# A change to a kernel

A Trainium2 kernel in raw Bass. Each change is traced through the code before it is run; then its result is given, and at the end why.

## The inputs

From the reference program:

~~~python
D_MODEL = 1024
BATCH = 1
SEQ = 1024
DEPTH = 1
DEC_BATCH = 8
DEC_SEQ = 8
PAST_LEN = 1024
PAGE_SIZE = 128
M_HEADS = 4
M_DQK = 128
M_DV = D_MODEL // M_HEADS
M_CHUNK = 64
A_HEADS = 16
A_KV = 4
A_HD = D_MODEL // A_HEADS
A_GROUP = A_HEADS // A_KV
WINDOW = 128
WIN_CACHE = min(WINDOW, PAST_LEN)
D_FF = 4 * D_MODEL
EPS = 1e-6
F_BIAS = 3.0
_SIZES = (M_HEADS * M_DQK, M_HEADS * M_DQK, M_HEADS * M_DV, M_HEADS * M_DV, M_HEADS, M_HEADS,
          A_HEADS * A_HD, A_KV * A_HD, A_KV * A_HD, D_MODEL, D_MODEL)
D_IN = 2 * M_HEADS * M_DQK + 2 * M_HEADS * M_DV + 2 * M_HEADS + A_HEADS * A_HD + 2 * A_KV * A_HD + 2 * D_MODEL
kernel_name = 'hybrid_mlstm_swa_sink_decoder_step'
_drawn_inputs = setup_inputs
def setup_inputs(seed: int = 0) -> dict:
    key = jax.random.key(seed)
    ks = jax.random.split(key, 20)
    nrm = lambda k, shape, scale: jax.random.normal(k, shape, jnp.float32) * scale
    b_i = nrm(ks[9], (DEPTH, M_HEADS), 0.1)
    b_f = F_BIAS + nrm(ks[10], (DEPTH, M_HEADS), 0.5)
    return {
        'x_prompt': nrm(ks[0], (BATCH, SEQ, D_MODEL), 1.0),
        'x_sample': nrm(ks[1], (DEC_BATCH, DEC_SEQ, D_MODEL), 1.0),
        'state_C': nrm(ks[2], (DEPTH, DEC_BATCH, M_HEADS, M_DQK, M_DV), 0.3),
        'state_n': nrm(ks[3], (DEPTH, DEC_BATCH, M_HEADS, M_DQK), 1.0),
        'state_m': jax.random.uniform(ks[4], (DEPTH, DEC_BATCH, M_HEADS), jnp.float32, -1.0, 1.0),
        'cache_k': nrm(ks[5], (DEPTH, DEC_BATCH, WIN_CACHE, A_KV, A_HD), 1.0),
        'cache_v': nrm(ks[6], (DEPTH, DEC_BATCH, WIN_CACHE, A_KV, A_HD), 1.0),
        'norm_attn': 1.0 + nrm(ks[7], (DEPTH, D_MODEL), 0.02),
        'w_in': nrm(ks[8], (DEPTH, D_MODEL, D_IN), D_MODEL ** -0.5),
        'b_gate': jnp.concatenate([b_i, b_f], axis=-1),
        'mlstm_norm': 1.0 + nrm(ks[11], (DEPTH, M_HEADS * M_DV), 0.02),
        'sinks': nrm(ks[12], (DEPTH, A_HEADS), 0.5),
        'w_out': nrm(ks[13], (DEPTH, D_MODEL, D_MODEL), D_MODEL ** -0.5),
        'norm_mlp': 1.0 + nrm(ks[14], (DEPTH, D_MODEL), 0.02),
        'w_up': nrm(ks[15], (DEPTH, D_MODEL, D_FF), D_MODEL ** -0.5),
        'w_down': nrm(ks[16], (DEPTH, D_FF, D_MODEL), D_FF ** -0.5),
        'norm_final': 1.0 + nrm(ks[17], (D_MODEL,), 0.02),
    }
def setup_inputs(seed=0):
    import zlib
    import numpy as np
    out = dict(_drawn_inputs(seed))
    spreads = {}
    factors = {'mlstm_norm': 21.572, 'sinks': 200.0, 'norm_mlp': 9.047, 'norm_final': 23.528}
    for name, (base, spread) in spreads.items():
        noise = np.random.default_rng([zlib.crc32(name.encode()), seed]).standard_normal(out[name].shape)
        drawn = base * np.exp(spread * noise) if base else spread * noise
        out[name] = __import__('jax').numpy.asarray(drawn.astype(out[name].dtype))
    for name, factor in factors.items():
        out[name] = (out[name] * factor).astype(out[name].dtype)
    return out
~~~

## The kernel

This version passes the check below. Parts that the changes do not touch are left out, as marked.

~~~python
from contextlib import ExitStack
import concourse.bass as bass
from concourse import mybir
F32 = mybir.dt.float32
F32R = mybir.dt.float32r
I32 = mybir.dt.int32
ALU = mybir.AluOpType
ACT = mybir.ActivationFunctionType
P = 128
D = 1024
SEQ = 1024
NSEQ = 8
DSEQ = 8
T = SEQ + NSEQ * DSEQ
NT = (T + P - 1) // P
KT = D // P
# ... lines 17 to 25 left out
EPS = 1e-6
# ... lines 27 to 33 left out
C_AK = C_AQ + D
C_AV = C_AK + NKV * HD
C_GA = C_AV + NKV * HD
C_GB = C_GA + D
# ... lines 38 to 40 left out
QK_SCALE = float(DK) ** -0.5
ATT_SCALE = float(HD) ** -0.5
NG = FF // WCOLS
def rows_of(i):
    return P if i < NT - 1 else T - P * (NT - 1)
# ... lines 46 to 52 left out
    return out
BLOCKS = block_list()
NPROJ = len(BLOCKS) - 4
NATURAL = ("v", "av", "out")
def n_units(b):
    return NT if BLOCKS[b][0] in NATURAL else 2 * len(CHUNKS)
def side_by_side(b, u):
    return b > 0 and BLOCKS[b][0] in ("v", "av") and u == NT - 1
V_ADDS = [b for b in range(NPROJ) if side_by_side(b, NT - 1)]
FIRST_UNIT = [sum(n_units(x) for x in range(b)) for b in range(NPROJ + 1)]
PROJ_UNITS = FIRST_UNIT[NPROJ]
OUT_UNITS = 4 * NT
B_MLP = len(BLOCKS)
RING = 3
SPLIT_AT = 3
WARM = 14
NB = SEQ // P
# ... lines 70 to 75 stand in the diff
UP_ORDER = [(0, 1), (0, 2), (1, 1), (1, 2), (0, 0), (1, 0)]
HT = SEQ // 2
HB = HT // P
HD2 = D // 2
LAST = NG - 1
A11, A12, A22, A21, S1, S2, S3, S4 = 0, 1, 2, 3, 3, 4, 5, 6
B11, B12, B21, B22, T1, T2, T3, T4 = range(8)
PLACE = ["P5 0", "P5 1", "P5 2", "P5 3", "P1 0", "N 0", "P1 1", "N 1", "P1 2", "P7 0", "P7 1", "P1 3", "P7 2", "P7 3",
         "P2 0", "P6 0", "P6 1", "P2 1", "P6 2", "P6 3", "P2 2", "P4 0", "P4 1", "P2 3", "P4 2", "P4 3",
         "P3 0", "P3 1", "P3 2", "P3 3"]
BY_POOL = [x for x in PLACE if x[:2] in ("P1", "P2")]
BY_DVE = [x for x in PLACE if x[:2] not in ("P1", "P2")]
DN_UNITS, DN_READS, DN_COPIES = len(PLACE), len(BY_DVE), len(BY_POOL)
BANKS = 8
LAST_BANKS = (4, 5, 6, 7, 2, 3)
def up_unit_of(g, u):
    return (FIRST_ORDER if isinstance(g, int) and g == 0 else UP_ORDER)[u]
def unit_bank(g, u):
    return (0, 1, 2, 3, 6, 7)[u] if isinstance(g, int) and g == 0 else (6, 7, 0, 1, 2, 3)[u]
def hid_parts(g, u):
# ... lines 96 to 101 left out
    else:
        if c0 < HT:
            out.append((A11 * HT + c0, c0, min(cn, HT - c0)))
        if isinstance(g, int) and g == LAST and c0 + cn > HT:
# ... lines 106 to 108 left out
def tile_of(t):
    return t % NT if t < 2 * NT else DN_ORDER[t % NT]
def units_of(first, last):
    return [(b, u) for b in range(first, last + 1) for u in range(n_units(b))]
def spread(units, slots):
    n, out, at = sum(slots), [], 0
    for k in range(len(slots)):
        upto = -(-len(units) * sum(slots[:k + 1]) // n)
        out.append(units[at:upto])
        at = upto
# ... lines 119 to 121 left out
SAMPLE_AT = ORDER.index(NT - 1)
# ... lines 123 to 127 left out
    out, at = [], 1
# ... lines 129 to 144 left out
def pairs_before(s):
    p, x = divmod(s, NT)
    return p * PAIRS + sum(len(pairs_in(y)) for y in range(x))
# ... lines 148 to 151 left out
ATT_UNITS = [sum(len(x) for x in y) for y in (FILL_P0, FILL_SS, FILL_P1)]
BANK_OF, BANK_BEFORE, _used = [], [], {}
for _n in range(PROJ_UNITS):
    _at = _n - ATT_FIRST
    in_prompt = 0 <= _at < ATT_UNITS[0] or ATT_UNITS[0] + ATT_UNITS[1] <= _at < sum(ATT_UNITS)
# ... lines 157 to 164 left out
def layer_kernel(nc, x_prompt, x_sample, state_C, state_n, state_m, cache_k, cache_v, norm_attn, w_in, b_gate,
# ... lines 166 to 180 left out
    with ctx:
# ... lines 182 to 186 left out
        def sem(name):
            return ctx.enter_context(nc.semaphore(name))
# ... lines 189 to 194 left out
        gain_b = sb("gain_b", [P, D])
# ... lines 196 to 201 left out
        stat = sb("stat", [P, 3, NT])
        rstd = sb("rstd", [P, 3, NT])
        neghalf = sb("neghalf", [P, 2])
# ... lines 205 to 207 left out
        with ExitStack() as s:
            a = scope_alloc(s)
            x2 = a("x2", [P, NT, D])
# ... lines 211 to 219 left out
            with ExitStack() as s2:
                a2 = scope_alloc(s2)
                ybuf = a2("ybuf", [P, 2, D])
                junk2 = a2("junk2", [P, D])
# ... lines 224 to 229 left out
        with ExitStack() as s:
            a = scope_alloc(s)
            xin = a("xin", [P, 3, D])
            xn = a("xn", [P, 2, D])
            junk = a("junk", [P, D])
# ... lines 235 to 307 left out
        gain_in = sem("gain_in")
        const_in = sem("const_in")
        consts = sem("consts")
        norm_sq = sem("norm_sq")
        norm_rs = sem("norm_rs")
# ... lines 313 to 318 left out
        gemm_v = sem("gemm_v")
        free_v = sem("free_v")
# ... lines 321 to 396 left out
        hi_done = sem("hi_done")
        sq_done = sem("sq_done")
        lo_done = sem("lo_done")
        up_lo = sem("up_lo")
        t_f = sem("t_f")
        t_h = sem("t_h")
        t_l = sem("t_l")
        s_f = sem("s_f")
        s_h = sem("s_h")
        s_l = sem("s_l")
        free_c = sem("free_c")
        c_added = sem("c_added")
        joined = sem("joined")
        halves = sem("halves")
        lowered = sem("lowered")
        y_out = [sem(f"y_out{n}") for n in range(2)]
# ... lines 413 to 418 stand in the diff
            return t[:, b % 2, k * n:(k + 1) * n]
        def w_stat(t, b, k, tile):
            return w_view(t, b, k)[:, tile * P:(tile + 1) * P]
        def part_cols(b, half):
            n = BLK if b == 0 else KT * WCOLS
            return slice(0, n) if half is None else slice(half * (n // 2), (half + 1) * (n // 2))
        def mq(p, hh, at):
            return hT[:, p * GRP + hh, at]
        def mk(p, hh, at):
            return hT[:, p * GRP + 2 + hh, at]
        def half_view(n, rows):
            return bank[n][:, :].rearrange("p (k t) -> p k t", t=P)[:, :, 0:rows]
        RAW_DMAS = [{"aq": 4, "mo": 4, "ga": 4, "gb": 4, "out": 2}.get(x[0], 1) for x in BLOCKS]
        RAW_DMAS[0] = 1
        RAW_AT = [16 * sum(RAW_DMAS[b % 2:b + 1:2]) for b in range(B_MLP)]
        RAW_ALL = RAW_AT[-2:]
        def by_group(v):
            return v.rearrange("t (g c) -> t g c", g=GRP)
        def cols(i):
            return slice(i * P, i * P + rows_of(i))
# ... lines 439 to 455 left out
        def made(g, name):
            return g * DN_UNITS + (OUT_UNITS + PLACE.index(name) + 1)
        def read(g, n):
            return g * DN_READS + (OUT_UNITS + n)
# ... lines 460 to 465 left out
        def _(sp):
            def load_block(b):
# ... lines 468 to 478 left out
                elif kind in ("v", "mk", "mq", "av", "ak"):
# ... lines 480 to 482 left out
                elif kind == "out":
# ... lines 484 to 504 left out
            sp.dma_start(gain_b[:, :], norm_attn[0].partition_broadcast(P)).then_inc(gain_in, 16)
# ... lines 506 to 562 left out
            def mlstm(p):
# ... lines 564 to 572 left out
                for x in range(S_PER):
# ... lines 574 to 580 left out
                    elif p:
# ... lines 582 to 605 left out
            def sampled(fills):
# ... lines 607 to 632 left out
                for s in range(NSEQ):
                    at = slice(s * DSEQ, (s + 1) * DSEQ)
# ... lines 635 to 650 left out
            sp.dma_start(gain_b[:, :], norm_mlp[0].partition_broadcast(P)).then_inc(gain_in, 16)
            load_block(NPROJ + 1)
            sp.wait_ge(mg_lo, NT)
            for i in range(NT):
                sp.dma_start(x2[0:rows_of(i), i, :], x_rows(i)).then_inc(x2_in[i], 16)
# ... lines 656 to 659 left out
                             w_up_k[:, :, bass.ds(g * WCOLS, WCOLS)]).then_inc(raw_in[0], 16)
            def dn_dma(g):
                sp.dma_start(raw[:, 1, 0:2 * D].rearrange("p (k c) -> p k c", k=2),
                             w_dn_k[:, bass.ds(2 * g, 2), :]).then_inc(raw_in[1], 16)
            sp.wait_ge(gemm_v, 3 * NT)
            up_dma(0)
            sp.wait_ge(gemm_v, OUT_UNITS)
            dn_dma(0)
            with sp.Fori(1, NG) as g:
                sp.wait_ge(gemm_a, g * UP_UNITS + PROJ_UNITS)
                up_dma(g)
                sp.wait_ge(gemm_v, g * DN_UNITS + OUT_UNITS)
                dn_dma(g)
            sp.wait_ge(c_added, LAST * DN_COPIES)
            sp.dma_start(gain_b[:, :], norm_final.partition_broadcast(P)).then_inc(gain_in, 16)
            sp.wait_ge(free_v, read(LAST, 2))
# ... lines 676 to 686 stand in the diff
            sp.wait_ge(cin_out[1], 2 * 16 * PAIRS)
            sp.wait_ge(out_dma, 16 * (2 * NSEQ + 2 + 2 + 2 * NSEQ))
            sp.wait_ge(y_out[0], 16 * ((NT + 1) // 2 + 1))
            sp.wait_ge(y_out[1], 16 * (NT // 2))
        @block.tensor
        def _(pe):
            def tr(out, in_, rows):
                return nc.tensor.transpose(out, in_, ident[0:rows, 0:rows])
            def norm_transposes(t, src):
                i = t % NT
                rows = rows_of(i)
                pe.wait_ge(norm_xn, t + 1)
                for h in range(2):
                    n = 2 * t + h
                    if n >= 4:
                        pe.wait_ge(norm_lo, n - 3)
# ... lines 703 to 821 left out
            def ml_pair(s, g):
# ... lines 823 to 831 left out
                for half in range(2):
                    rows = slice(32 * half, 32 * half + 32)
# ... lines 834 to 874 left out
            def at_scores(u):
# ... lines 876 to 878 left out
                for g in range(2):
                    for qb in range(2):
                        k0, k1 = (64 * qb if i else P), 192 + 64 * qb
                        for half in range(2):
                            at, q = slice(64 * half, 64 * half + 64), slice(64 * qb, 64 * qb + 64)
# ... lines 884 to 894 left out
            def at_values(pair):
# ... lines 896 to 898 left out
                elif pair:
                    pe.wait_ge(at_o, pair)
                u = 2 * pair + 1
                for kb in range(2):
                    if kb:
                        pe.wait_ge(at_p1, u + 1)
                    elif i:
# ... lines 906 to 921 left out
            def ss_scores(b):
# ... lines 923 to 926 left out
                for kv in range(NKV):
                    p, half = divmod(kv, 2)
                    at = slice(64 * half, 64 * half + 64)
# ... lines 930 to 940 left out
            def ss_values(b):
# ... lines 942 to 945 left out
                for x in range(2):
                    for kv in range(NKV):
                        rows, at = slice(32 * kv, 32 * kv + 32), slice(kv * HD, kv * HD + HD)
# ... lines 949 to 1030 left out
            for cq in range(4):
                b = NPROJ + cq
                pe.wait_ge(w_lo_done, b + 1)
                for i in range(NT):
# ... lines 1035 to 1037 left out
                    if m >= out_ring(m):
                        pe.wait_ge(free_v, m - out_ring(m) + 1)
                    step = 0
                    if i == NT - 1:
# ... lines 1042 to 1048 left out
                        if cq == 3:
                            norm_transposes(NT + i - 2, ybuf)
# ... lines 1051 to 1060 left out
                    if cq == 3 and i >= 2:
                        norm_transposes(NT + i - 2, ybuf)
            def up_unit(g, u):
                tile, c = up_unit_of(g, u)
                c0, cn = CHUNKS[c]
                if not isinstance(g, int) or g:
                    name = PLACE[DN_UNITS - BANKS + u]
                    if name in BY_DVE:
                        pe.wait_ge(free_v, read(g, BY_DVE.index(name) + 1 - DN_READS))
                    else:
                        pe.wait_ge(free_c, g * DN_COPIES + (BY_POOL.index(name) + 1 - DN_COPIES))
# ... lines 1072 to 1083 left out
            def take_bank(g, name):
                m = PLACE.index(name)
# ... lines 1086 to 1088 left out
                elif m < 6:
                    if later:
                        pe.wait_ge(free_v, read(g, BY_DVE.index(PLACE[DN_UNITS - 6 + m]) + 1 - DN_READS))
                elif m < BANKS:
                    pe.wait_ge(free_a, g * UP_UNITS + (PROJ_UNITS + (m - 6 if later else m - 2) + 1))
                elif PLACE[m - BANKS] in BY_DVE:
                    pe.wait_ge(free_v, read(g, BY_DVE.index(PLACE[m - BANKS]) + 1))
                else:
                    pe.wait_ge(free_c, g * DN_COPIES + (BY_POOL.index(PLACE[m - BANKS]) + 1))
# ... lines 1098 to 1105 left out
            def sampled_rows(out, half):
                for k in range(2):
                    for w in (w_hi, w_lo):
                        last = nc.tensor.matmul(out[:, :], smp[:, k, :],
                                                w[:, 1, k * D + half * HD2:k * D + (half + 1) * HD2],
# ... lines 1111 to 1151 left out
            def last_down():
                g = LAST
                pe.wait_ge(w_lo_done, g + (B_MLP + 1))
                pe.wait_ge(lo_done, g * UP_UNITS + 4)
                for n, i in enumerate(DN_ORDER):
                    if n == 1:
                        pe.wait_ge(lo_done, g * UP_UNITS + UP_UNITS)
                    for half in range(2):
                        d = 2 * n + half
                        if d < 2:
                            pe.wait_ge(free_v, read(g, d - 1))
                        elif d < len(LAST_BANKS):
                            pe.wait_ge(free_a, g * UP_UNITS + PROJ_UNITS + (0, 1, 4, 5)[d - 2] + 1)
                        else:
                            pe.wait_ge(free_v, read(g, d - len(LAST_BANKS) + 1))
# ... lines 1167 to 1180 left out
            norm_transposes(2 * NT - 2, ybuf)
            pe.wait_ge(norm_lo, 2 * (NT + 6))
            up_unit(0, 1)
            norm_transposes(2 * NT - 1, ybuf)
# ... lines 1185 to 1188 left out
            with pe.Fori(1, LAST) as g:
                up(g)
                down(g)
            up(LAST)
            last_down()
        @block.scalar
        def _(act):
            chain = [0]
            def link(ins):
                chain[0] += 1
                ins.then_inc(act_chain, 1)
                act.wait_ge(act_chain, chain[0])
            def split(b, half=None):
                act.wait_ge(raw_in[b % 2], RAW_AT[b])
                at = part_cols(b, half)
                nc.scalar.activation(w_hi[:, b % 2, at], raw[:, b % 2, at], ACT.Copy)\
                    .then_inc(w_hi_half if half == 0 else w_hi_done, 1)
            def square(t, src, to):
                rows = rows_of(tile_of(t))
                if t:
                    act.wait_ge(norm_sq, t)
                ins = nc.scalar.activation(to[0:rows, :], src, ACT.Square,
                                           accum_out=stat[0:rows, t // NT, t % NT:t % NT + 1])
                ins.then_inc(norm_sq, 1)
            def round_x(t):
                i = t % NT
                for h in range(2):
# ... lines 1216 to 1219 left out
                    nc.scalar.activation(xT_hi[:, 4 * h:4 * h + 4, cols(i)], half_view(4 + n % 4, rows_of(i)),
                                         ACT.Copy).then_inc(norm_hi, 1)
            def second_half(b, src):
                if V_ADDS.index(b):
                    act.wait_ge(v_added, V_ADDS.index(b))
                return nc.scalar.activation(sig[0:NS, 0, 0:WCOLS], src[NS:P, 0:WCOLS], ACT.Copy)
            def read_unit(b, u):
# ... lines 1227 to 1230 left out
                if kind == "v":
                    r = rows_of(u)
                    off = 8 if b == 0 else 0
                    if b == 0:
                        nc.scalar.activation(gnat[0:r, u, :], src[0:r, 0:8], ACT.Copy)
# ... lines 1236 to 1239 left out
                    ins = nc.scalar.activation(dst, src[0:r, off:off + DV], ACT.Copy)
# ... lines 1241 to 1243 left out
                elif kind == "av":
# ... lines 1245 to 1248 left out
                    ins = nc.scalar.activation(avn[0:r, u, :], src[0:r, 0:WCOLS], ACT.Copy)
# ... lines 1250 to 1252 left out
                elif kind == "ak":
                    tile, (c0, cn) = u // 3, CHUNKS[u % 3]
                    nc.scalar.activation(akT[:, tile, c0:c0 + cn], src[:, 0:cn], ACT.Copy).then_inc(free_a, 1)
                elif kind in ("mk", "mq", "aq"):
# ... lines 1257 to 1265 left out
                    else:
                        dst = (mk if kind == "mk" else mq)(BLOCKS[b][1], tile, slice(c0, c0 + cn))
                    nc.scalar.activation(dst, src[:, 0:cn], ACT.Copy,
                                         scale=QK_SCALE if kind == "mq" else 1.0).then_inc(free_a, 1)
                else:
# ... lines 1271 to 1276 left out
                    nc.scalar.activation(sig[:, m % 2, 0:cn], src[:, 0:cn], ACT.Tanh, scale=0.5).then_inc(free_a, 1)
            def gate_rows_act():
# ... lines 1279 to 1290 left out
                link(nc.scalar.activation(row_t[:, :], row_f[:, :], ACT.Abs))
                link(nc.scalar.activation(row_t[:, :], row_t[:, :], ACT.Exp, scale=-1.0))
                nc.scalar.activation(row_t[:, :], row_t[:, :], ACT.Ln, bias=1.0).then_inc(gate_ln, 1)
            def gate_exps():
                act.wait_ge(gate_arg, 1)
                nc.scalar.activation(row_t[:, :], row_t[:, :], ACT.Exp).then_inc(gate_exp, 1)
                nc.scalar.activation(q4[64:64 + MH, :], row_m[:, :], ACT.Exp, scale=-1.0).then_inc(gate_exp, 1)
# ... lines 1298 to 1302 left out
            def ml_keys(s):
# ... lines 1304 to 1312 left out
                for hh in range(2):
                    ins = nc.scalar.activation(kw[0:n, s % 2, hh, :], bank[4][0:n, hh * P:(hh + 1) * P], ACT.Copy,
                                               scale=nat[0:n, i, 3, 2 * p + hh:2 * p + hh + 1])
                ins.then_inc(ml_kw, 1)
            def ml_second(s):
# ... lines 1318 to 1325 left out
                nc.scalar.activation(hh_b[0:n, s % 2, :, 0, :], by_group(bank[6][0:n, 0:DV]), ACT.Copy,
                                     scale=small[0:n, s % 2, 2:3]).then_inc(ml_h0, 1)
                for hh in range(2):
# ... lines 1329 to 1331 left out
                    ins = nc.scalar.activation(by_group(hjunk[0:n, :]), hh_b[0:n, s % 2, :, hh, :], ACT.Square,
                                               accum_out=small[0:n, s % 2, 4 + hh:5 + hh])
                    ins.then_inc(ml_ss, 1)
            def ml_third(s):
# ... lines 1336 to 1338 left out
                nc.scalar.activation(hT[:, p * GRP:(p + 1) * GRP, cols(i)], half_view(3, n), ACT.Copy)\
# ... lines 1340 to 1366 left out
            def at_exps(u):
# ... lines 1368 to 1371 left out
                for x in range(GRP):
                    g = x % 2
                    ins = nc.scalar.activation(prob[:, u % 2, x, :], score_bank(u, x // 2)[:, g * 256 + P:g * 256 + 256],
                                               ACT.Exp, bias=ast[:, u % 2, 2, x:x + 1], scale=ATT_SCALE,
                                               accum_out=ast[:, u % 2, 4, x:x + 1])
                ins.then_inc(at_e, 1)
            def at_copy(u):
# ... lines 1379 to 1381 left out
                nc.scalar.activation(pT[:, u % 2, 0, :], bank[6][:, :], ACT.Copy).then_inc(at_pc, 1)
            def at_out(pair):
                i, p, _ = at_unit(2 * pair)
                act.wait_ge(at_v, pair + 1)
                nc.scalar.activation(aqT[:, p * GRP:(p + 1) * GRP, cols(i)], half_view(7, P), ACT.Copy).then_inc(at_o, 1)
            def ss_keys(b):
# ... lines 1388 to 1390 left out
                nc.scalar.activation(kcT[:, b % 2, :, :], bank[3][:, 0:256].rearrange("c (p w) -> c p w", p=2),
                                     ACT.Copy).then_inc(sk_e, 1)
            def ss_exps(b):
                act.wait_ge(ss_m, b + 1)
                nc.scalar.activation(sst[:, b % 2, 3:4], sst[:, b % 2, 3:4], ACT.Exp)
                nc.scalar.activation(sprob[:, b % 2, :], sprob[:, b % 2, :], ACT.Exp, bias=sst[:, b % 2, 2:3],
                                     scale=ATT_SCALE, accum_out=sst[:, b % 2, 4:5]).then_inc(ss_e, 1)
            def ss_pT(b):
# ... lines 1399 to 1401 left out
                nc.scalar.activation(spT[:, 0, :], bank[5][:, 0:P], ACT.Copy)
                nc.scalar.activation(spT[0:64, 1, :], bank[5][0:64, P:2 * P], ACT.Copy).then_inc(ss_te, 1)
            def ss_out(b):
                act.wait_ge(ss_ot, b + 1)
                for half in range(2):
                    at = slice(64 * half, 64 * half + 64)
                    src = bank[7][at, 0:P].rearrange("c (p h r) -> c p h r", p=2, h=2)[:, :, half, :]
                    dst = aqT[at, :, SEQ + b * DSEQ:SEQ + (b + 1) * DSEQ]
                    for p in range(2):
                        ins = nc.scalar.activation(dst[:, p * GRP:(p + 1) * GRP, :],
                                                   src[:, p, :].rearrange("c (g t) -> c g t", g=GRP), ACT.Copy)
# ... lines 1413 to 1433 left out
            def sampled_act(fills):
                act.wait_ge(ko_t, 2)
                nc.scalar.activation(kout[:, 0, :], bank[5][:, 0:256], ACT.Copy).then_inc(ko_e, 1)
                nc.scalar.activation(kout[0:64, 1, :], bank[6][0:64, 0:256], ACT.Copy).then_inc(ko_e, 1)
# ... lines 1438 to 1450 left out
            def square_x(i):
                act.wait_ge(x_in[i % 3], 16 * (i // 3 + 1))
                square(i, xin[0:rows_of(i), i % 3, :], junk)
            square_x(0)
            act.wait_ge(raw_first, 32)
            nc.scalar.activation(w_hi[:, 0, part_cols(0, 0)], raw[:, 0, part_cols(0, 0)], ACT.Copy).then_inc(w_first, 1)
# ... lines 1457 to 1459 left out
            nc.scalar.activation(w_hi[:, 0, part_cols(0, 1)], raw[:, 0, part_cols(0, 1)], ACT.Copy).then_inc(w_hi_done, 1)
# ... lines 1461 to 1483 left out
            nc.scalar.activation(xm[:, 0, :, :], hT[:, :, cols(0)], ACT.Copy).then_inc(mg_hi, 1)
            fill([last])
            act.wait_ge(gemm_a, PROJ_UNITS)
            for i in range(1, NT):
# ... lines 1488 to 1492 left out
                nc.scalar.activation(to, hT[:, :, cols(i)], ACT.Copy).then_inc(mg_hi, 1)
# ... lines 1494 to 1496 left out
            def split_mlp(raw_n, slot):
                act.wait_ge(raw_in[slot], raw_n)
                n = KT * WCOLS
                nc.scalar.activation(w_hi[:, slot, 0:n], raw[:, slot, 0:n], ACT.Copy).then_inc(w_hi_done, 1)
            for i in range(NT):
                t = NT + i
                act.wait_ge(free_v, 3 * NT + i + 1)
                square(t, x2[0:rows_of(i), i, :], junk2)
# ... lines 1505 to 1509 left out
            def split_hid(g, u):
                tile, parts, m = hid_parts(g, u)
                c0 = CHUNKS[up_unit_of(g, u)[1]][0]
                for to, at, n in parts:
                    ins = nc.scalar.activation(a_hi[:, to:to + n], relu[:, u % 2, at - c0:at - c0 + n], ACT.Square)
                if m:
                    ins = nc.scalar.activation(smp[:, tile, 0:m], relu[:, u % 2, SEQ - c0:SEQ - c0 + m], ACT.Square)
                ins.then_inc(hi_done, 1)
            def round_sum(g, n):
                act.wait_ge(s_f, g * 4 + (n - S1 + 1))
                nc.scalar.activation(a_hi[:, n * HT:(n + 1) * HT], sf[:, n, :], ACT.Copy).then_inc(s_h, 1)
            def read_up(g):
                sums = not isinstance(g, int) or g < LAST
                for u in range(UP_UNITS):
# ... lines 1524 to 1533 left out
                    if u == 2 and sums:
                        act.wait_ge(t_f, g * 4 + 4)
                        nc.scalar.activation(t_hi[:, :], tf[:, :], ACT.Copy).then_inc(t_h, 1)
# ... lines 1537 to 1541 left out
            def copy_product(g, name):
                e = BY_POOL.index(name)
# ... lines 1544 to 1547 left out
                nc.scalar.activation(gain_b[:, at:at + HD2], bank[PLACE.index(name) % BANKS][:, :],
                                     ACT.Copy).then_inc(free_c, 1)
            def read_down(g):
                round_sum(g, S4)
                copy_product(g, "P1 0")
                copy_product(g, "P1 1")
                copy_product(g, "P1 2")
                copy_product(g, "P1 3")
                split_mlp(g * 16 + (RAW_ALL[0] + 32), 0)
                copy_product(g, "P2 0")
                copy_product(g, "P2 1")
                copy_product(g, "P2 2")
                copy_product(g, "P2 3")
            read_up(0)
            act.wait_ge(norm_xn, 2 * NT)
            read_down(0)
            with act.Fori(1, LAST) as g:
# ... lines 1565 to 1576 stand in the diff
            def link(ins):
                chain[0] += 1
                ins.then_inc(dve_chain, 1)
                dve.wait_ge(dve_chain, chain[0])
            def split(b, half=None):
                if half == 0:
                    dve.wait_ge(w_hi_half, b - 1)
                else:
                    dve.wait_ge(w_hi_done, b + 1)
                at = part_cols(b, half)
                ins = nc.vector.tensor_tensor(w_lo[:, b % 2, at], raw[:, b % 2, at], w_hi[:, b % 2, at].bitcast(F32),
                                              ALU.subtract)
                if half != 0:
                    ins.then_inc(w_lo_done, 1)
            def normalise(t, src, dst, wait_slot):
                i = t % NT
                rows = rows_of(tile_of(t))
                dve.wait_ge(norm_rs, t + 1)
                wait_slot()
                return nc.vector.scalar_tensor_tensor(dst[0:rows, i % 2, :], src, rstd[0:rows, t // NT, i:i + 1],
                                                      gain_b[0:rows, :], ALU.mult, ALU.mult)
            def norm_tile(t, src, dst):
                def slot():
                    if t % NT >= 2:
                        dve.wait_ge(norm_tp, 2 * (t - 1))
                normalise(t, src, dst, slot).then_inc(norm_xn, 1)
# ... lines 1603 to 1611 left out
            def gate_scans():
                dve.wait_ge(gate_ln, 1)
                dve.wait_ge(consts, 3)
                link(nc.vector.scalar_tensor_tensor(row_f[:, :], row_f[:, :], 0.0, row_t[:, :], ALU.min, ALU.subtract))
                nc.vector.tensor_tensor_scan(row_b[:, :], row_r[:, :], row_f[:, :], 0.0, ALU.mult, ALU.add)
                nc.vector.tensor_tensor_scan(row_m[:, 0:SEQ], row_f[:, 0:SEQ], row_i[:, 0:SEQ], 0.0, ALU.add, ALU.max)
                for b in range(NSEQ):
                    at = slice(SEQ + b * DSEQ, SEQ + (b + 1) * DSEQ)
                    ins = nc.vector.tensor_tensor_scan(row_m[:, at], row_f[:, at], row_i[:, at], sm_rows[:, b:b + 1],
                                                       ALU.add, ALU.max)
                link(ins)
                nc.vector.tensor_tensor(q4[0:MH, :], row_i[:, :], row_b[:, :], ALU.subtract)
                link(nc.vector.tensor_tensor(row_x[:, :], row_b[:, :], row_m[:, :], ALU.subtract))
# ... lines 1625 to 1667 left out
            def ml_weigh(s):
# ... lines 1669 to 1672 left out
                nc.vector.tensor_tensor(w, bank[5][0:n, 0:256].rearrange("s (h t) -> s h t", h=2)[:, :, 0:n], w,
                                        ALU.mult).then_inc(ml_sw, 1)
            def ml_norm(s):
                n = rows_of(tile_of_step(s))
                dve.wait_ge(ml_rs, s + 1)
                for hh in range(2):
                    v = hh_b[0:n, s % 2, :, hh, :]
                    ins = nc.vector.tensor_scalar(v, v, small[0:n, s % 2, 6 + hh:7 + hh], None, ALU.mult)
                ins.then_inc(ml_hn, 1)
            def sampled_states(p, g):
                hh, j = divmod(g, 4)
                dve.wait_ge(ml_su, PAIRS * p + g + 1)
                for half in range(2):
                    b = 4 * half + j
                    v = Cin[:, hh, b, :]
                    ins = nc.vector.scalar_tensor_tensor(v, v, dec[:, 2 * p + hh, 8 + b:9 + b], bank[4 + half][:, 0:VA],
                                                         ALU.mult, ALU.add)
                ins.then_inc(ml_sc, 1)
            def ml_second(s):
# ... lines 1692 to 1694 left out
                link(nc.vector.tensor_tensor(small[0:n, s % 2, 2:4], small[0:n, s % 2, 0:2],
# ... lines 1696 to 1699 left out
                nc.vector.tensor_scalar(hh_b[0:n, s % 2, :, 1, :], by_group(bank[7][0:n, 0:DV]), small[0:n, s % 2, 3:4], None,
                                        ALU.mult).then_inc(ml_h1, 1)
                if i < NT - 1:
# ... lines 1703 to 1708 left out
                    for hh in range(2):
                        if i == 0:
                            ins = nc.vector.tensor_copy(Cst[:, p, hh, :], bank[4 + hh][:, 0:VA])
                        else:
                            ins = nc.vector.scalar_tensor_tensor(Cst[:, p, hh, :], Cst[:, p, hh, :],
                                                                 dec[:, 2 * p + hh, i:i + 1], bank[4 + hh][:, 0:VA],
                                                                 ALU.mult, ALU.add)
# ... lines 1716 to 1754 left out
            def at_mask(u):
# ... lines 1756 to 1769 left out
                link(ins)
# ... lines 1771 to 1773 left out
                link(ins)
# ... lines 1775 to 1777 left out
                link(nc.vector.scalar_tensor_tensor(by_half(1), by_half(0), ATT_SCALE, sk, ALU.mult, ALU.max))
                nc.vector.tensor_scalar(st[:, 2, :], st[:, 1, :], -1.0, None, ALU.mult)
                nc.vector.tensor_tensor(by_half(3), sk, by_half(1), ALU.subtract).then_inc(at_m, 1)
            def at_divide(u):
                dve.wait_ge(at_e, u + 1)
                st = ast[:, u % 2]
                link(nc.vector.tensor_tensor(st[:, 5, :], st[:, 4, :], st[:, 3, :], ALU.add))
                link(nc.vector.reciprocal(st[:, 5, :], st[:, 5, :]))
                v = prob[:, u % 2, :, :]
                nc.vector.tensor_tensor(v, v, st[:, 5, :].unsqueeze(2).broadcast_to([P, GRP, P]),
                                        ALU.mult).then_inc(at_p, 1)
            def ss_mask(b):
# ... lines 1790 to 1796 left out
                for x, lo, hi, m in ((0, 0, WIN, 0), (5, WIN, WIN + 64, own)):
                    ins = nc.vector.tensor_tensor_reduce(out=sprob[:, b % 2, lo:hi], in0=bank[4][:, lo:hi],
                                                         in1=smask[:, m:m + hi - lo], scale=1.0, scalar=-BIG,
                                                         op0=ALU.add, op1=ALU.max, accum_out=st[:, x:x + 1])
                link(ins)
                link(nc.vector.tensor_tensor(st[:, 0:1], st[:, 0:1], st[:, 5:6], ALU.max))
                link(nc.vector.scalar_tensor_tensor(st[:, 1:2], st[:, 0:1], ATT_SCALE, sink_s[:, :], ALU.mult, ALU.max))
                nc.vector.tensor_scalar(st[:, 2:3], st[:, 1:2], -1.0, None, ALU.mult)
                nc.vector.tensor_tensor(st[:, 3:4], sink_s[:, :], st[:, 1:2], ALU.subtract).then_inc(ss_m, 1)
            def ss_divide(b):
                dve.wait_ge(ss_e, b + 1)
                st = sst[:, b % 2]
                link(nc.vector.tensor_tensor(st[:, 5:6], st[:, 4:5], st[:, 3:4], ALU.add))
                link(nc.vector.reciprocal(st[:, 5:6], st[:, 5:6]))
                v = sprob[:, b % 2, :]
                nc.vector.tensor_scalar(v, v, st[:, 5:6], None, ALU.mult).then_inc(ss_p, 1)
            def ss_gather(b):
# ... lines 1814 to 1816 left out
                if b == 0:
                    link(nc.vector.memset(o2[:, :], 0.0))
                for kv in range(NKV):
                    at = slice(32 * kv, 32 * kv + 32)
# ... lines 1821 to 1858 left out
            def gated(b, u):
# ... lines 1860 to 1866 left out
                if kind == "mo":
                    link(nc.vector.tensor_scalar(g, g, 1.0, mnorm[:, j:j + 1], ALU.add, ALU.mult))
                    nc.vector.tensor_tensor(h, h, g, ALU.mult).then_inc(sg_use, 1)
                elif kind == "ga":
                    dve.wait_ge(sg_use, m - 5)
                    nc.vector.scalar_tensor_tensor(h, g, 1.0, h, ALU.add, ALU.mult).then_inc(sg_use, 1)
                else:
# ... lines 1874 to 1877 left out
                    link(nc.vector.scalar_tensor_tensor(a, g, 1.0, a, ALU.add, ALU.mult))
                    nc.vector.scalar_tensor_tensor(h, a, 0.5, h, ALU.mult, ALU.add).then_inc(sg_use, 1)
            dve.wait_ge(gain_in, 16)
# ... lines 1881 to 1898 left out
            link(nc.vector.tensor_scalar(mnorm[:, :], mnorm[:, :], 0.25, None, ALU.mult))
# ... lines 1900 to 1923 left out
            def split_mlp(count, slot):
                dve.wait_ge(w_hi_done, count)
                n = KT * WCOLS
                nc.vector.tensor_tensor(w_lo[:, slot, 0:n], raw[:, slot, 0:n], w_hi[:, slot, 0:n].bitcast(F32),
                                        ALU.subtract).then_inc(w_lo_done if slot else up_lo, 1)
            for cq in range(4):
                for i in range(NT):
# ... lines 1931 to 1936 left out
                    if m == 0:
                        nc.vector.memset(x2[NS:P, NT - 1, :], 0.0)
                    dve.wait_ge(gemm_v, m + 1)
                    v = x2[0:r, i, cq // 2 * 512:cq // 2 * 512 + 512]
                    ins = nc.vector.tensor_tensor(v, bank[m % out_ring(m)][0:r, :], v, ALU.add)
                    if i == NT - 1:
                        link(ins)
                        ins = nc.vector.tensor_tensor(v, bank[m % out_ring(m)][NS:P, :], v, ALU.add)
                    ins.then_inc(free_v, 1)
                    if cq < 3:
                        continue
                    if i == 1:
                        dve.wait_ge(gain_in, 32)
                    if i >= 1:
                        norm_tile(NT + i - 1, x2[:, i - 1, :], ybuf)
# ... lines 1952 to 1955 left out
            norm_tile(2 * NT - 1, x2[0:rows_of(NT - 1), NT - 1, :], ybuf)
            rest_x(2 * NT - 2)
            rest_x(2 * NT - 1)
            def rest_sum(n):
                at = slice(n * HT, (n + 1) * HT)
# ... lines 1961 to 1979 left out
            def hidden(g):
                sums = not isinstance(g, int) or g < LAST
                if not sums:
                    dve.wait_ge(c_added, LAST * DN_COPIES - 4)
                    link(nc.vector.tensor_tensor(e6[:, :, :], e6[:, :, :], e1[:, :, :], ALU.add))
                for u in range(UP_UNITS):
# ... lines 1986 to 1988 left out
                    nc.vector.tensor_tensor(hf[:, tile, c0:c0 + cn], relu[:, u % 2, 0:cn], relu[:, u % 2, 0:cn],
                                            ALU.mult).then_inc(sq_done, 1)
# ... lines 1991 to 2030 left out
            def join(u):
                lo, hi = x2[:, HB:2 * HB, 0:HD2], x2[:, HB:2 * HB, HD2:D]
                if u == 0:
                    link(nc.vector.tensor_tensor(hi, hi, e6[:, :, :], ALU.add))
                elif u == 3:
                    nc.vector.tensor_tensor(lo, lo, hi, ALU.add).then_inc(joined, 1)
                elif u == 4:
                    nc.vector.tensor_tensor(e6[:, :, :], e6[:, :, :], e5[:, :, :], ALU.add).then_inc(joined, 1)
            def add(g, name, v, first=False):
                dve.wait_ge(gemm_v, made(g, name))
                src = bank[PLACE.index(name) % BANKS][:, :]
                if first:
                    nc.vector.tensor_copy(v, src).then_inc(free_v, 1)
                else:
                    nc.vector.tensor_tensor(v, src, v, ALU.add).then_inc(free_v, 1)
            def half_of(i, half):
                return x2[:, i, half * HD2:(half + 1) * HD2]
# ... lines 2048 to 2065 left out
            def accumulate(n):
                i = DN_ORDER[n]
                for half in range(2):
                    d = 2 * n + half
                    dve.wait_ge(gemm_v, LAST * DN_UNITS + OUT_UNITS + d + 1)
                    v = half_of(i, half)
                    if i < HB:
                        dve.wait_ge(halves, HB * half + i + 1)
                    nc.vector.tensor_tensor(v, bank[LAST_BANKS[d % len(LAST_BANKS)]][:, :], v, ALU.add).then_inc(free_v, 1)
            def fold():
                dve.wait_ge(folded, 16)
                v = x2[0:NS, NT - 1, :]
                nc.vector.tensor_tensor(v, hf[0:NS, 0, 0:D], v, ALU.add).then_inc(folded_in, 1)
            hidden(0)
            collect(0)
            with dve.Fori(1, LAST) as g:
                hidden(g)
                collect(g)
            hidden(LAST)
            hi = x2[:, HB:2 * HB, HD2:D]
            dve.wait_ge(joined, 1)
            link(nc.vector.tensor_tensor(hi, hi, e5[:, :, :], ALU.add))
            dve.wait_ge(gain_in, 48)
            def final(n):
                i = DN_ORDER[n]
                def slot():
                    if n >= 2:
                        dve.wait_ge(y_out[n % 2], 16 * (n // 2))
# ... lines 2094 to 2115 stand in the diff
        def _(pool):
            chain = [0]
            def link(ins):
                chain[0] += 1
                ins.then_inc(pool_chain, 1)
                pool.wait_ge(pool_chain, chain[0])
            def keep_where(t, pattern, base, ch, op, fill):
                return nc.gpsimd.affine_select(out=t, in_=t, compare_op=op, fill=fill, base=base, pattern=pattern,
                                               channel_multiplier=ch)
            nc.gpsimd.memset(neghalf[:, :], -0.5)
            link(nc.gpsimd.memset(ident[:, :], 0.0))
            keep_where(ident[:, :], [[-1, P]], 0, 1, ALU.not_equal, 1.0).then_inc(consts, 1)
            def rms(t):
                rows = rows_of(tile_of(t))
                pool.wait_ge(norm_sq, t + 1)
                v = rstd[0:rows, t // NT, t % NT:t % NT + 1]
                link(nc.gpsimd.tensor_scalar(v, stat[0:rows, t // NT, t % NT:t % NT + 1], 1.0 / D, EPS,
                                             ALU.mult, ALU.add))
                nc.gpsimd.tensor_tensor(v, v, neghalf[0:rows, 0:1], ALU.pow).then_inc(norm_rs, 1)
            for t in range(NT):
                rms(t)
# ... lines 2137 to 2139 left out
            link(nc.gpsimd.memset(causal[:, :], BIG))
            keep_where(causal[:, :], [[1, P]], 0, -1, ALU.is_ge, -BIG)
            link(keep_where(causal8[:, :], [[1, 64]], 0, -1, ALU.is_ge, -BIG))
            c8 = causal8[:, :].rearrange("s (b t) -> s b t", t=DSEQ)
            keep_where(c8, [[-DSEQ, NSEQ], [0, DSEQ]], 0, 1, ALU.is_ge, -BIG)
            link(keep_where(seq_ind[:, :], [[-DSEQ, NSEQ]], 0, 1, ALU.is_ge, 0.0))
            link(keep_where(seq_ind[:, :], [[DSEQ, NSEQ]], DSEQ - 1, -1, ALU.is_ge, 0.0))
# ... lines 2147 to 2149 left out
            link(nc.gpsimd.memset(row_r[:, :], 1.0))
# ... lines 2151 to 2155 left out
            def ml_query(s):
# ... lines 2157 to 2163 left out
                if i < NT - 1:
                    nc.gpsimd.tensor_tensor(qs[:, s % 2, :, 0:n], hT[:, p * GRP:p * GRP + 2, cols(i)], bc[:, s % 2, 2:4, 0:n],
                                            ALU.mult).then_inc(ml_qs, 1)
                    return
                for hh in range(2):
                    dst = qz[:, hh, :, :].rearrange("c a (j x) -> c a j x", x=40)[:, :, :, 0:DSEQ]
                    ins = nc.gpsimd.tensor_tensor(dst, mq(p, hh, cols(i)).rearrange("c (a j t) -> c a j t", a=2, t=DSEQ),
                                                  bc[:, s % 2, 2 + hh, 0:n].rearrange("c (a j t) -> c a j t", a=2, t=DSEQ),
                                                  ALU.mult)
                ins.then_inc(ml_qs, 1)
            def ml_keys(s):
# ... lines 2175 to 2179 left out
                for hh in range(2):
                    ins = nc.gpsimd.tensor_tensor(kwz[:, hh, :, :],
                                                  kw[0:n, s % 2, hh, :].unsqueeze(1).broadcast_to([n, 4, DK]),
                                                  seq_ind[:, 0:4].unsqueeze(2).broadcast_to([n, 4, DK]),
                                                  ALU.mult)
                ins.then_inc(ml_kz, 1)
            def ml_rms(s):
# ... lines 2187 to 2189 left out
                link(nc.gpsimd.tensor_scalar(v, small[0:n, s % 2, 4:6], 1.0 / DV, EPS, ALU.mult, ALU.add))
                nc.gpsimd.tensor_tensor(v, v, neghalf[0:n, :], ALU.pow).then_inc(ml_rs, 1)
# ... lines 2192 to 2209 left out
            link(nc.gpsimd.memset(smask[0:DSEQ, :], 0.0))
# ... lines 2211 to 2213 left out
            link(keep_where(new, [[-1, MASKW - WIN]], own, 1, ALU.is_ge, -BIG))
            keep_where(new, [[1, MASKW - WIN]], -own, 0, ALU.is_ge, -BIG).then_inc(mask_made, 1)
            nc.gpsimd.memset(nbig[:, :], -BIG).then_inc(consts, 1)
            link(nc.gpsimd.memset(amask[:, :], 1.0))
# ... lines 2218 to 2227 left out
            for t in range(NT, 2 * NT):
                rms(t)
            def add_product(g, name):
                e, q = BY_POOL.index(name), int(name[-1])
                pool.wait_ge(free_c, g * DN_COPIES + (e + 1))
                at = (e % 2) * HD2
                v = e1[:, q, :] if name[:2] == "P1" else x2[:, q, 0:HD2]
                nc.gpsimd.tensor_tensor(v, gain_b[:, at:at + HD2], v, ALU.add).then_inc(c_added, 1)
# ... lines 2236 to 2244 left out
                for q in range(4):
                    add_product(g, f"P2 {q}")
            link(nc.gpsimd.memset(e1[:, :, :], 0.0))
            pool.wait_ge(norm_tp, 4 * NT)
            pool.wait_ge(norm_sq, 2 * NT)
            lo, hi = x2[:, HB:2 * HB, 0:HD2], x2[:, HB:2 * HB, HD2:D]
            nc.gpsimd.tensor_tensor(lo, lo, hi, ALU.subtract).then_inc(lowered, 1)
            step(0)
            with pool.Fori(1, LAST) as g:
                step(g)
            pool.wait_ge(c_added, LAST * DN_COPIES)
            for q in range(HB):
                v = x2[:, q, 0:HD2]
                nc.gpsimd.tensor_tensor(v, v, e1[:, q, :], ALU.add).then_inc(halves, 1)
            pool.wait_ge(joined, 2)
            pool.wait_ge(lo_done, LAST * UP_UNITS + UP_UNITS)
# ... lines 2261 to 2268 stand in the diff
         (1, 1, WIN, NKV, HD), (1, 1, WIN, NKV, HD), (1, NSEQ, MH, DK, DV), (1, NSEQ, MH, DK), (1, NSEQ, MH),
         (1, NSEQ, WIN, NKV, HD), (1, NSEQ, WIN, NKV, HD)]
def kernel(**inputs):
    import numpy as _np
    import concourse.bacc as _bacc
    from concourse import mybir as _mybir
    from concourse.bass_utils import run_bass_kernel_spmd as _run
    nc = _bacc.Bacc("TRN2", target_bir_lowering=False, num_devices=1, dynamic_dma_scratch_size=1024)
    arrays, args = {}, []
    for name in _INS:
        a = _np.ascontiguousarray(inputs[name])
        arrays[f"in_{name}"] = a
        args.append(nc.dram_tensor(f"in_{name}", a.shape, _mybir.dt.from_np(a.dtype), kind="ExternalInput").ap())
    for i, shape in enumerate(_OUTS):
        args.append(nc.dram_tensor(f"out_{i}", shape, _mybir.dt.float32, kind="ExternalOutput").ap())
    layer_kernel(nc, *args)
    r = _run(nc, [arrays], core_ids=[0])
    return tuple(r.results[0][f"out_{i}"] for i in range(len(_OUTS)))
~~~

## The check

Each version is built for the chip and then run in the instruction-level simulator with its race detector on. The run must end, and the outputs must be finite and agree with the reference within bounds. A version can fail by a data race, a semaphore race, a deadlock, NaN or inf, wrong values, a read of memory that it has not written, or a refusal by the build. The simulator fills memory that was never written with NaN and refuses most reads of bytes that still belong to an earlier tile.

## Change 1, to the kernel above

~~~diff
--- before.py
+++ after.py
@@ -70,6 +70,7 @@
 MASKW = WIN + (2 * NSEQ - 1) * DSEQ
 UP_UNITS = 2 * len(CHUNKS)
 LAST_UNITS = 2 * NT
+Y_POOL = (1, 3, 5)
 DN_ORDER = [NT - 1, 0, 4, 1, 5, 2, 6, 3, 7]
 NS = NSEQ * DSEQ
 FIRST_ORDER = [(0, 0), (0, 1), (0, 2), (1, 1), (1, 2), (1, 0)]
@@ -413,6 +414,11 @@
         folded = sem("folded")
         folded_in = sem("folded_in")
         y_rdy = sem("y_rdy")
+        y_scaled = sem("y_scaled")
+        y_pool = sem("y_pool")
+        y_gained = sem("y_gained")
+        y_last = sem("y_last")
+        sq_half = sem("sq_half")
         out_dma = sem("out_dma")
         def w_view(t, b, k):
             n = WCOLS + 8 if b == 0 else WCOLS
@@ -676,11 +682,17 @@
             sp.dma_start(hf[0:NS, 0, 0:D], x2[NS:P, NT - 1, :]).then_inc(folded, 16)
             *sooner, i = DN_ORDER
             for n, t in enumerate(sooner):
-                sp.wait_ge(y_rdy, n + 1)
+                if n in Y_POOL:
+                    sp.wait_ge(y_pool, Y_POOL.index(n) + 1)
+                else:
+                    sp.wait_ge(y_rdy, n + 1 - sum(x < n for x in Y_POOL))
                 sp.dma_start(y_rows(t), ybuf[0:rows_of(t), n % 2, :]).then_inc(y_out[n % 2], 16)
             for half in range(2):
                 at = slice(half * 512, half * 512 + 512)
-                sp.wait_ge(y_rdy, NT + half)
+                if half:
+                    sp.wait_ge(y_last, 1)
+                else:
+                    sp.wait_ge(y_rdy, NT - len(Y_POOL))
                 sp.dma_start(y_rows(i)[:, at], ybuf[:, (NT - 1) % 2, at]).then_inc(y_out[(NT - 1) % 2], 16)
             sp.wait_ge(pc_out, 64)
             sp.wait_ge(cin_out[0], 2 * 16 * PAIRS)
@@ -1565,12 +1577,33 @@
                 read_up(g)
                 read_down(g)
             read_up(LAST)
+            def scale_row(n):
+                i = DN_ORDER[n]
+                act.wait_ge(norm_rs, 2 * NT + n + 1)
+                if n >= 2:
+                    act.wait_ge(y_out[n % 2], 16 * (n // 2))
+                nc.scalar.activation(ybuf[:, n % 2, :], x2[:, i, :], ACT.Copy,
+                                     scale=rstd[:, 2, n:n + 1]).then_inc(y_scaled, 1)
             for n, i in enumerate(DN_ORDER):
                 if i == NT - 1:
                     act.wait_ge(folded_in, 1)
-                else:
+                elif n < NT - 1:
                     act.wait_ge(free_v, read(LAST, 2 * n + 2))
-                square(2 * NT + n, x2[0:rows_of(i), i, :], junk2)
+                if n < NT - 1:
+                    square(2 * NT + n, x2[0:rows_of(i), i, :], junk2)
+                if n - 1 in Y_POOL:
+                    scale_row(n - 1)
+            act.wait_ge(norm_sq, 3 * NT - 1)
+            for half in range(2):
+                at = slice(half * 512, half * 512 + 512)
+                act.wait_ge(free_v, read(LAST, 2 * NT - 1 + half))
+                ins = nc.scalar.activation(junk2[:, at], x2[:, DN_ORDER[-1], at], ACT.Square,
+                                           accum_out=stat[:, 2 * half, NT - 1:NT])
+                ins.then_inc(norm_sq if half else sq_half, 1)
+            act.wait_ge(norm_rs, 3 * NT)
+            act.wait_ge(y_gained, 1)
+            nc.scalar.activation(ybuf[:, (NT - 1) % 2, 512:D], ybuf[:, (NT - 1) % 2, 512:D], ACT.Copy,
+                                 scale=rstd[:, 2, NT - 1:NT]).then_inc(y_last, 1)
         @block.vector
         def _(dve):
             chain = [0]
@@ -2094,22 +2127,20 @@
                 if n < NT - 1:
                     normalise(2 * NT + n, x2[0:rows_of(i), i, :], ybuf, slot).then_inc(y_rdy, 1)
                     return
+                slot()
+                nc.vector.tensor_tensor(ybuf[:, n % 2, 512:D], x2[:, i, 512:D], gain_b[:, 512:D],
+                                        ALU.mult).then_inc(y_gained, 1)
                 dve.wait_ge(norm_rs, 3 * NT)
-                slot()
-                for half in range(2):
-                    at = slice(half * 512, half * 512 + 512)
-                    nc.vector.scalar_tensor_tensor(ybuf[:, n % 2, at], x2[:, i, at], rstd[:, 2, n:n + 1], gain_b[:, at],
-                                                   ALU.mult, ALU.mult).then_inc(y_rdy, 1)
+                nc.vector.scalar_tensor_tensor(ybuf[:, n % 2, 0:512], x2[:, i, 0:512], rstd[:, 2, n:n + 1],
+                                               gain_b[:, 0:512], ALU.mult, ALU.mult).then_inc(y_rdy, 1)
             accumulate(0)
             accumulate(1)
             accumulate(2)
             fold()
-            for n in range(2, NT):
-                if n > 2:
-                    accumulate(n)
-                if n <= 3:
-                    final(n - 2)
-                if n >= 3:
+            final(0)
+            for n in range(3, NT):
+                accumulate(n)
+                if n - 1 not in Y_POOL:
                     final(n - 1)
             final(NT - 1)
         @block.gpsimd
@@ -2261,8 +2292,21 @@
             for q in range(HB):
                 lo = x2[:, q, HD2:D]
                 nc.gpsimd.tensor_tensor(lo, lo, e6[:, q, :], ALU.add).then_inc(halves, 1)
-            for t in range(2 * NT, 3 * NT):
-                rms(t)
+            def scaled_by_gain(n):
+                pool.wait_ge(y_scaled, Y_POOL.index(n) + 1)
+                v = ybuf[:, n % 2, :]
+                nc.gpsimd.tensor_tensor(v, v, gain_b[:, :], ALU.mult).then_inc(y_pool, 1)
+            pool.wait_ge(gain_in, 48)
+            for n in range(NT - 1):
+                rms(2 * NT + n)
+                if n - 1 in Y_POOL:
+                    scaled_by_gain(n - 1)
+            v = rstd[:, 2, NT - 1:NT]
+            pool.wait_ge(sq_half, 1)
+            link(nc.gpsimd.tensor_scalar(v, stat[:, 0, NT - 1:NT], 1.0 / D, EPS, ALU.mult, ALU.add))
+            pool.wait_ge(norm_sq, 3 * NT)
+            link(nc.gpsimd.tensor_scalar(v, stat[:, 2, NT - 1:NT], 1.0 / D, v, ALU.mult, ALU.add))
+            nc.gpsimd.tensor_tensor(v, v, neghalf[:, 0:1], ALU.pow).then_inc(norm_rs, 1)
 _INS = ["x_prompt", "x_sample", "state_C", "state_n", "state_m", "cache_k", "cache_v", "norm_attn", "w_in", "b_gate",
         "mlstm_norm", "sinks", "w_out", "norm_mlp", "w_up", "w_down", "norm_final"]
 _OUTS = [(1, SEQ, D), (NSEQ, DSEQ, D), (1, 1, MH, DK, DV), (1, 1, MH, DK), (1, 1, MH),
~~~

### Trace

1. Hunks, in order.
 - `Y_POOL = (1, 3, 5)`.
 - Five new semaphores: `y_scaled`, `y_pool`, `y_gained`, `y_last`, `sq_half`.
 - SP: output waits are split between `y_pool`, `y_rdy` and `y_last`.
 - ACT: `scale_row` writes `ybuf`. The last square is cut into two halves, with accumulators in `stat[:, 0, 8]` and `stat[:, 2, 8]`. A last in-place scale covers `ybuf[:, 0, 512:D]`.
 - DVE: `final(NT-1)` first multiplies `x2[:, 7, 512:D]` by the gain, then waits for `norm_rs`. `final` is skipped for n in 1, 3, 5.
 - Pool: `scaled_by_gain`, plus a hand-built rms for the last tile.

2. Constants. T = 1088, NT = 9, `rows_of(8)` = 64. `DN_ORDER` = [8, 0, 4, 1, 5, 2, 6, 3, 7], so n = 1, 3, 5 are tiles 0, 1, 2 and n = 8 is tile 7. All of these except tile 8 have 128 rows, so full-partition operands in `scale_row` and the last-tile code are in range.

3. Do the SP counts match? DVE raises `y_rdy` for n = 0, 2, 4, 6, 7, 8. SP waits `n + 1 - sum(...)`: n=0→1, n=2→2, n=4→3, n=6→4, n=7→5, and the last first half 9-3=6. `y_pool` is 1, 2, 3 for n = 1, 3, 5. The second half waits `y_last` 1. Every count equals the matching producer's ordinal.

4. Slot reuse. `scale_row(3)` waits `y_out[1]` >= 16 (DMA n=1). `scale_row(5)` waits 32 (n=1, 3). `final(7)` waits 48 (n=1, 3, 5). `final(8)` waits `y_out[0]` >= 64 (n=0, 2, 4, 6). At each point no later DMA on that semaphore can have been issued, so each full count means landed data. The end totals are 6*16 = 16*(5+1) and 4*16, as SP's closing waits ask.

5. Can the cycle ACT, Pool, SP, DVE lock up?
 - First trip: ACT squares n=0, 1, 2, giving `norm_sq` 2NT+3. `scale_row(1)` waits `norm_rs` 2NT+2, which Pool gives after rms of n=0, 1. Pool then does rms n=2 and waits `y_scaled` 1.
 - Middle trip: `scale_row(3)` follows square 4 and waits `y_out[1]` 16. That needs `y_pool` 1, already raised by Pool after rms 2.
 - Late trip: `scale_row(5)` follows square 6 and needs DMA n=3. That needs `y_pool` 2, raised after rms 4, and SP passing n=2, which needs `final(2)` after `accumulate(3)`. DVE reaches it.
 - Last: `final(7)` needs square 7. ACT does that after `scale_row(5)`, with `free_v` at read 16, before `accumulate(8)`.
 No circular wait appears.

6. Last square. `accumulate(8)` handles d = 16 and 17, so `free_v` reaches read(LAST, 17) and read(LAST, 18). ACT waits `2*NT - 1 + half` = 17, 18, matching column halves 0:512 and 512:1024. `act.wait_ge(norm_sq, 3 * NT - 1)` covers the previous write of `junk2`: eight squares bring 2NT to 2NT+8 = 26 = 3NT-1. The two halves write disjoint `junk2` columns.

7. Last rms. Pool makes v = s0/D + EPS, linked, then v = s1/D + v, linked, then the power. `sq_half` 1 and `norm_sq` 27 come before the reads. The old content of `stat[:, 0, 8]` was consumed by Pool's first-phase `rms(8)`, and ACT's `norm_rs` waits follow that. The sum is the full mean of squares plus EPS. The value is right and the rows are initialised.

8. Pool and gain. `pool.wait_ge(gain_in, 48)` stands before the first read of the final gain in `gain_b`. `scaled_by_gain` reads `ybuf` after `y_scaled`, and SP reads it after `y_pool`. These handovers are covered.

9. ACT's final scale. It waits `norm_rs` 27 and `y_gained` 1, then scales columns 512:D of slot 0 in place. DVE meanwhile writes columns 0:512. The regions are disjoint.

10. DVE end. The removed order in `final(8)` was `dve.wait_ge(norm_rs, 3 * NT)` before any read of `x2[:, 7]`. That wait implied ACT's square, which waited `free_v` for both halves of `accumulate(8)`. The new order puts `nc.vector.tensor_tensor(ybuf[:, n % 2, 512:D], x2[:, i, 512:D], gain_b[:, 512:D], ...)` ahead of it. Which wait now orders this read after the write of the same bytes by `accumulate(8)`, half 1?
 - `final(7)` waits `norm_rs` 2NT+8 = 26. This comes from square 7, which waited only read(LAST, 16); half 1 of `accumulate(8)` raises read(LAST, 18).
 - `final(7)` waits `y_out[1]` 48, whose newest source is DMA n=5, from Pool and ACT work on tile 2.
 - `final(8)`'s `slot()` waits `y_out[0]` 64, whose newest source is DMA n=6, from `final(6)`. That is issued before `accumulate(8)`.
 None reaches the increment to read(LAST, 18). The two instructions share the DVE queue, with only `final(7)`'s `scalar_tensor_tensor` between them.

11. Does queue order suffice? The Trainium skill's VectorE page says the drain does not make a same-engine read after write safe, and that such a dependence is treated as needing a semaphore. It also measured that one intervening DVE op removes the stale data on silicon. So real values would probably be right, while the ordering formally lacks a semaphore.

12. How does the passing code treat this? DVE dependences are closed by `link`, for instance in `at_divide` and after `link(nc.vector.tensor_scalar(g, g, 1.0, ...))`. More telling, before `link(nc.vector.tensor_tensor(hi, hi, e5...))` DVE waits on its own increment with `dve.wait_ge(joined, 1)`. That increment comes at u == 3, with further DVE instructions in between. The printed code thus does not count intervening instructions as order. The new multiply has no such wait.

13. Other DVE reads. `final(0)`, `final(2)`, `final(4)`, `final(6)` and `final(7)` read `x2` after `norm_rs`, which follows ACT's `free_v` wait for that tile. The later first-half operation in `final(8)` is behind `norm_rs` 27. Only the early multiply is exposed.

14. Weighing. Counts, slots, values and liveness close. One fault stands: the read of `x2[:, 7, 512:D]` by the `y_gained` multiply is not ordered after `accumulate(8)`'s write. It holds on every schedule, since no wait carries the order. A race detector that follows semaphores should report it. The remaining doubt is whether the detector accepts the intervening instruction as order. The forecast is a data race.

Verdict before the run: it fails with a data race (chance of passing: 23 in 100).

### Result

The version failed with a data race.

~~~text
RaceCondition: Single-core race (core 0)
READ(x2) without proper synchronization with prior op WRITE(x2) which is DVE instruction #1747, but this READ is only synchronized with DVE instructions through #1745.
Prior Instruction I-11926 : DVE TensorTensor wait:S[gemm_v]>=504 out=[dt.float32@x2_set+7680:[[9216, 128], [1, 512]]] in=[dt.float32@bank3_set:[[512, 128], [1, 512]], dt.float32@x2_set+7680:[[9216, 128], [1, 512]]] op=AluOpType.add  update:S[free_v]++1
Current Instruction I-11931 : DVE TensorTensor wait:S[y_out0]>=64 out=[dt.float32@ybuf_set+512:[[2048, 128], [1, 512]]] in=[dt.float32@x2_set+7680:[[9216, 128], [1, 512]], dt.float32@gain_b_set+512:[[1024, 128], [1, 512]]] op=AluOpType.mult  update:S[y_gained]++1
~~~

## Trying a fix

Step 10 found this fault: write #1747 (I-11926, `gemm_v` >= 504, `bank3`) is half 1 of `accumulate(8)`; I-11931 is the `y_gained` multiply, ordered through #1745 only. The repair must wait for write #1747's own `free_v` increment, read(LAST, 18), before that multiply.

~~~diff
--- before.py
+++ after.py
@@ -2129,4 +2129,5 @@
                     return
                 slot()
+                dve.wait_ge(free_v, read(LAST, 2 * NT))
                 nc.vector.tensor_tensor(ybuf[:, n % 2, 512:D], x2[:, i, 512:D], gain_b[:, 512:D],
                                         ALU.mult).then_inc(y_gained, 1)
~~~

The last accumulate raises `free_v` to 15 * 22 + 36 + 18 = 384, which is `read(LAST, 2 * NT)` and the count ACT already awaits for half 1. The increment precedes the wait on DVE, so no deadlock arises, and the multiply is ordered behind the write. The early multiply still runs ahead of `norm_rs`. What remains is a second fault hidden behind the first, perhaps in a left-out part; the other printed handovers appear covered, so a pass is likely. Chance of passing: 90 in 100.

The patched version passed the check.

The pass confirms that a wait on the last accumulate's own increment supplies the missing order; the patched version was not run on a chip. The patch cures the fault. The multiply now waits for half 1's add to complete, which the data dependence needs, and it still precedes the `norm_rs` wait, so no part of the change is given up. The "must" in the try is too strict: a wait on any increment that can come only after that add has finished would also do, as the old `norm_rs` wait did.

## Why change 1 failed

The deciding rule comes from the message: DVE queue order alone does not order this read after the write. Before the change, `dve.wait_ge(norm_rs, 3 * NT)` stood first and carried the order through ACT's square and Pool's rms.

On a chip, the Trainium skill's VectorE page reports that one intervening DVE op removed the stale read on trn2, and the multiply of `final(7)` stands between. By that measurement only the checker objects, though the page also says the compiler wants a semaphore. Not run on a chip.

The trace in hindsight. The forecast was right, by the right cause. Step 10 decided it: it followed `final(7)`'s two waits and `slot()` and found none that reaches read(LAST, 18).

One detail of step 13 is false: for `final(0)`, tile 8, ACT waits `act.wait_ge(folded_in, 1)`, not `free_v`. That increment comes from the DVE add in `fold()`, so the read is still ordered and the verdict is untouched.

Step 12's remark that the `joined` increment has "further DVE instructions in between" rests partly on left-out lines of `hidden`, and was used only as support.

The result settles step 14's doubt: the intervening `final(7)` multiply does not count as order for the detector. The patched version's pass agrees with the counts and liveness closed in steps 3 to 9.

To carry over. When a VectorE read is moved ahead of a wait, list the earlier writes of the bytes it reads whose order came through that wait, the same engine's own writes included, and check that a remaining wait still orders the read after each of them.
